# A change to a kernel

A Trainium2 kernel in raw Bass. Each change is traced through the code before it is run; then its result is given, and at the end why.

## The inputs

From the reference program:

~~~python
D_MODEL = 1024
BATCH = 1
SEQ = 256
DEPTH = 2
HEAD_DIM = 64
N_Q_HEADS = 8
N_KV_HEADS = 2
GQA_GROUP = N_Q_HEADS // N_KV_HEADS
ATTN_WIDTH = N_Q_HEADS * HEAD_DIM
KV_WIDTH = N_KV_HEADS * HEAD_DIM
QKV_COLS = ATTN_WIDTH + 2 * KV_WIDTH
CONV_WIDTH = D_MODEL - ATTN_WIDTH
IN_COLS = QKV_COLS + 3 * CONV_WIDTH
D_FF = 2752
BLOCK = 128
WINDOW = 128
N_BUCKETS = 32
MAX_DISTANCE = 128
GRID_W = 64
ROPE_THETA = 10000.0
SHORT_K = 3
HYENA_EMB = 33
HYENA_FILTER_WIDTH = 64
HYENA_MIN_DECAY = math.log(1e-2) / 0.3
HYENA_MAX_DECAY = math.log(1e-2) / 1.5
EPS = 1e-6
NEG_INF = -1e30
N_EVEN = (DEPTH + 1) // 2
N_ODD = DEPTH // 2
DEPTH_2 = 1
MEM_LEN = 256
LRU_WIDTH = 512
LRU_BLOCKS = 8
LRU_BLOCK = LRU_WIDTH // LRU_BLOCKS
CONV_WIDTH_2 = 4
LRU_C = 8.0
MLA_HEADS = 8
QK_NOPE = 64
QK_ROPE = 32
QK_HEAD = QK_NOPE + QK_ROPE
V_DIM = 64
Q_LORA = 256
KV_LORA = 128
MLA_WIDTH = MLA_HEADS * V_DIM
Q_BLOCK = 128
MIX_WIDTH = LRU_WIDTH + MLA_WIDTH
OFF_Y = LRU_WIDTH
MEM_HEADS = 4
def setup_inputs(seed=0):
    out = dict(first_inputs(seed))
    for name, value in second_inputs(seed + 1).items():
        if name != "x":
            out[name + "_2"] = value
    return out
def setup_inputs(seed=0):
    import zlib
    import numpy as np
    out = dict(_drawn_inputs(seed))
    spreads = {}
    factors = {'rel_table': 3.23,
     'norm_g': 3.282,
     'a_qk_g': 8.0,
     'a_sink': 8.0,
     'b_conv_b': 7.248,
     'c_qk_g': 8.0,
     'd_conv_b': 4.168,
     'd_f_b1': 4.389,
     'd_f_b2': 4.673,
     'd_f_b3': 3.906,
     'd_f_freq': 7.364,
     'lru_b_a_2': 64.0,
     'lru_b_i_2': 64.0,
     'q_a_norm_2': 2.679,
     'mla_q_norm_2': 3.827,
     'mla_k_norm_2': 2.885,
     'mem_attn_norm_2': 8.0,
     'mem_norm_2': 8.0,
     'mem_q_norm_2': 8.0,
     'mem_k_norm_2': 8.0,
     'ffn_conv_b_2': 64.0,
     'lru_conv_b_2': 3.65,
     'lru_out_norm_2': 4.334,
     'mla_out_norm_2': 4.944,
     'ffn_norm_2': 8.0}
    for name, (base, spread) in spreads.items():
        noise = np.random.default_rng([zlib.crc32(name.encode()), seed]).standard_normal(out[name].shape)
        drawn = base * np.exp(spread * noise) if base else spread * noise
        out[name] = __import__('jax').numpy.asarray(drawn.astype(out[name].dtype))
    for name, factor in factors.items():
        out[name] = (out[name] * factor).astype(out[name].dtype)
    return out
~~~

## The kernel

This version passes the check below. Parts that the changes do not touch are left out, as marked.

~~~python
import math
import numpy as np
import concourse.bass as bass
from concourse import mybir
ACT = mybir.ActivationFunctionType
ALU = mybir.AluOpType
AXX = mybir.AxisListType.X
F32 = mybir.dt.float32
F32R = mybir.dt.float32r
I32 = mybir.dt.int32
P = 128
S = 256
D = 1024
KD = D // P
HD = 64
NFF = 22
# ... lines 17 to 23 left out
PADL, PADR = 3, 3
# ... lines 25 to 33 left out
    at, out = 0, {}
# ... lines 35 to 38 left out
PARAM, N_PARAM = columns([
    ("b_mod", 144), ("norm_g", 48), ("a_qg", 1), ("a_kg", 1), ("c_qg", 1), ("c_kg", 1),
    ("sink", 8), ("bconv_w", 12), ("bconv_b", 4), ("dconv_w", 36), ("dconv_b", 12), ("skip", 4),
    ("f_b", 3), ("f_freq", 1), ("attn_norm", 8), ("lconv_w", 32), ("lconv_b", 8), ("l_ba", 8),
    ("l_bi", 8), ("l_lam", 8), ("qa_norm", 2), ("kva_norm", 1), ("mq_norm", 1), ("mk_norm", 1), ("mq_swap", 1), ("mk_swap", 1), ("mk_nope", 1),
    ("lru_norm", 4), ("mla_norm", 4), ("mem_attn_norm", 8), ("mem_norm", 8), ("memq_norm", 1),
# ... lines 45 to 51 stand in the diff
def mod_plan():
    slot = {i: i for i in range(HEAD_MODS)}
    slot.update({i: i % 4 for i in range(HEAD_MODS, 20)})
    slot.update({20: 0, 21: 4})
    slot.update({i: i % 4 for i in range(22, 34)})
    slot.update({i: 2 + i % 2 for i in range(34, 48)})
    ffns, rows = {}, {}
# ... lines 59 to 108 left out
ITEMS, UNITS = stream_plan()
# ... lines 110 to 127 left out
    def mark(self, family, *key, n=1):
        self.now[family] = self.now.get(family, 0) + n
        assert (family, key) not in self.found, (family, key)
        self.found[family, key] = self.now[family]
        return self.sem(family), n
    def at(self, family, *key):
        if self.known is not None:
            return self.sem(family), self.known[family, key]
        return self.sem(family), 1
def build(nc, stream, param_d, const_d, bias_d, filter_d, x_d, mem_d, pos_d, c_d, out_d, known):
    sig = Signals(nc, known)
    mark, at = sig.mark, sig.at
    def sb(name, cols, dt=F32):
# ... lines 141 to 144 left out
    par, con = sb("par", N_PARAM), sb("con", N_CONST)
# ... lines 146 to 155 left out
    PR = sb("PR", NPROJ * PW)[:, :].rearrange("p (c t) -> p c t", t=PW)
    pr_flat = PR.rearrange("p c t -> p (c t)")
    scr = sb("scr", 2 * ITEM)
    knorm, cond = sb("knorm", 8), sb("cond", D)
    modv = sb("modv", 144)
    adav = sb("adav", 2 * 3 * 16)[:, :].rearrange("p (i k c) -> p i k c", k=2, c=8)
    SG, GH, GL = chunks("SG", 2), chunks("GH", 2, F32R), chunks("GL", 2, F32R)
    hstd = sb("hstd", S)
# ... lines 164 to 166 left out
    V = att[:, 2048:3072].rearrange("p (t n) -> p t n", t=2)
    small = sb("small", 57)
    rates = sb("rates", 48)
    tmp = chunks("tmp", 2)
# ... lines 171 to 173 left out
    bank = [nc.alloc_psum_tensor(f"bank{b}", [P, 512], F32)[:, :] for b in range(8)]
# ... lines 175 to 183 left out
    lat = kf_flat[:, 0:4 * S].rearrange("p (c t) -> p c t", t=S)
    def prm(name, i=0, n=1, rows=P):
        a = PARAM[name][0] + i
        return par[0:rows, a:a + n]
    def cst(name, i=0, n=None, rows=P):
        a, w = CONST[name]
        return con[0:rows, a + i:a + i + (w if n is None else n)]
    def bst(name, rows=P):
# ... lines 192 to 196 left out
    ones = cst("ones")
    ident = cst("ident")
# ... lines 199 to 212 left out
        last = {}
        for u, (_, item, _) in enumerate(UNITS):
# ... lines 215 to 228 left out
    def raw(u):
        _, item, col = UNITS[u]
        return slot(item)[:, col:col + UNIT]
    def part(which, u, k, m=P):
# ... lines 233 to 239 left out
        return modv[:, a:a + 8]
    in_done = {8 * (3 * l + i) + 5: (l, i) for l in range(2) for i in range(3)}
    gate_done = {8 * (3 * l + i) + 7: (l, i) for l in range(2) for i in range(3)}
# ... lines 243 to 249 stand in the diff
    for l in range(2):
        for i in range(3):
            a, b = ada(l, i)
            NORMS["sub", l, i] = dict(src=X, n=KD, gain=a, shift=b, at=0)
    NORMS["attn2"] = dict(src=X, n=KD, gain=prm("attn_norm", 0, 8), shift=None, at=0)
    NORMS["ckv"] = dict(src=PR[:, 10:11, body], n=1, gain=prm("kva_norm"), shift=None, out=lat[:, 2:3, :], second=1)
    NORMS["lru"] = dict(src=PR[:, 4:8, body], n=4, gain=prm("lru_norm", 0, 4), shift=None, at=0,
# ... lines 257 to 263 left out
    def norm_sq(k, c):
        N = NORMS[k]
        return N["sq"][c] if "sq" in N else SQ[:, 4 * N.get("second", 0) + c, :]
    def norm_rstd(k):
        N = NORMS[k]
        return N["rstd"] if "rstd" in N else tmp[:, N.get("second", 0), :]
    def norm_stat(k):
        N = NORMS[k]
        e = N.get("second", 0)
        return N["stat"] if "stat" in N else bank[4 if k == "lru" else 6][:, e * S:(e + 1) * S]
    def normed(k, c):
        return ("normed" if "out" in NORMS[k] else "norm_low"), k, c
    def qk_chunks(n):
        return [PR[:, j, body] for j in range(n)]
    q96 = [MIX[0:96, h, :] for h in range(8)]
    k96_pairs = [PR[0:96, j:j + 2, body] for j in (12, 14, 16, 8)]
    k96 = [k96_pairs[h // 2][:, h % 2, :] for h in range(8)]
    q_rate = {a: rates[:, 0:2 * n].rearrange("p (t h) -> p h t", t=2) for a, n in (("m", 8), ("e", 4))}
# ... lines 282 to 298 stand in the diff
        return dict(q=PR[lo:lo + HD, h // 2, body], k=PR[lo:lo + HD, 4 + h // 4, body],
                    v=[V[:, t, HD * (h // 4):HD * (h // 4) + HD] for t in range(2)])
    def mla_head(h):
        return dict(q=q96[h], k=k96[h], v=[V[:, t, 64 * h:64 * h + 64] for t in range(2)])
    def mem_head(h):
        return dict(q=PR[:, h, body], k=MK[h], v=[MV[:, t, P * h:P * h + P] for t in range(2)])
    ATT = {
# ... lines 306 to 310 left out
    def score_bank(a, h):
        banks = ATT[a].get("score_banks", (4, 5))
# ... lines 313 to 320 left out
    def att_bank(a, c):
        banks = ATT[a].get("banks", (0, 1, 2, 3))
        return banks[c % len(banks)]
    def turn_bank(a, h):
        banks = ATT[a].get("turn", (6, 7))
# ... lines 326 to 378 left out
    def first_unit(name):
        return UNIT_AT[name, 0]
# ... lines 381 to 392 left out
    with nc.Block() as block:
        @block.sync
        def _(sp):
            sp.dma_start(cond[:, :], c_d.partition_broadcast(P)).then_inc(*mark("c_in", n=16))
            sp.dma_start(par[:, :], param_d).then_inc(*mark("par_in", n=16))
# ... lines 398 to 456 left out
        def _(pe):
            reader = {}
            def take(b, *who):
                if b in reader:
                    pe.wait_ge(*at(*reader[b]))
                reader[b] = who
# ... lines 463 to 488 left out
            def ffn(f):
# ... lines 490 to 525 left out
                def head_up(b, units):
# ... lines 527 to 533 left out
                    for a, u in units:
                        pe.wait_ge(*at(*low_of(u)))
                        for k in range(KD):
                            pe.matmul(b[:, a * S:(a + 1) * S], part(WL, u, k), XH[:, k, :], start=False, stop=False,
                                      skip_group_check=True)
# ... lines 539 to 545 left out
                def down(c):
# ... lines 547 to 551 left out
                    if c == NFF - 1 and f == 4:
                        pe.wait_ge(*at(*low_of(u)))
                        for m in range(KD):
                            for w, x in ((WH, GH), (WH, GL), (WL, GH)):
                                last = pe.matmul(out(m), part(w, u, m), x[:, c % 2, :], start=False, stop=(w is WL),
                                                 skip_group_check=True)
                            last.then_inc(*mark("ffn_out", f, m))
                        return
                    if c == NFF - 1:
# ... lines 561 to 563 left out
                        for m in range(KD):
                            before = pe.matmul(out(m), part(WL, p, m), GH[:, (c - 1) % 2, :], start=False, stop=False,
                                               skip_group_check=True)
                            if m == KD - 1:
                                before.then_inc(*mark("ffn_down", f, c - 1))
                            for w, x in ((WH, GH), (WH, GL), (WL, GH)):
                                last = pe.matmul(out(m), part(w, u, m), x[:, c % 2, :], start=False, stop=(w is WL),
                                                 skip_group_check=True)
# ... lines 572 to 581 left out
                    for m in range(KD):
                        if c == 0 and m % 2 == 0:
                            take(m // 2, "x_added", f"ffn{f}", m + 1)
                        pe.matmul(out(m), part(WH, u, m), GH[:, c % 2, :], start=(c == 0 and m % 2 == 0), stop=False,
                                  skip_group_check=True)
# ... lines 587 to 590 left out
                    for m in range(KD):
                        last = pe.matmul(out(m), part(WL, u, m), GH[:, c % 2, :], start=False, stop=False,
                                         skip_group_check=True)
# ... lines 594 to 637 left out
            def projection(name, high, low, order=None):
# ... lines 639 to 641 left out
                def passes(j, parts, ks=None, last_ks=True):
                    u = UNIT_AT[name, j // per]
                    blk, b = (j % per) * kc, proj_bank(name, j)
                    for p in parts:
# ... lines 646 to 652 left out
                        for k in (ks or range(kc)):
                            if j == 0 and p != "lh":
                                pe.wait_ge(*at(*(high(k) if p == "hh" else low(k))))
                            last = pe.matmul(bank[b][:, 0:S], part(w, u, blk + k), x[:, k, :],
                                             start=(opens and k == (ks or [0])[0]), stop=(p == parts[-1] and k == kc - 1),
                                             skip_group_check=True)
# ... lines 659 to 668 left out
            def unit(name, passes, j):
                passes(j, ["hh", "hl", "lh"]).then_inc(*mark("product", name, j))
            def proj(name, high, low, between=lambda j: None, groups=by_chunk):
                passes = projection(name, high, low, [k for g in groups for k in g or ()])
                proj_first(name, passes, groups)
                for j in range(2, PROJ[name]["n"]):
                    unit(name, passes, j)
# ... lines 676 to 700 stand in the diff
                    b = SWAP_BANK[k][i % len(SWAP_BANK[k])]
                    take(b, "turned_sin", k, j)
                    pe.wait_ge(*at("head_normed", k, j))
                    pe.matmul(bank[b][0:r, 0:S], swap, HEADS[k]["src"][j], start=True, stop=True)\
                        .then_inc(*mark("swapped", k, j))
            def attention(a, waits, fill=lambda h, k: None, lead=lambda: None):
                A = ATT[a]
# ... lines 708 to 826 left out
            for l in range(2):
# ... lines 828 to 833 left out
                proj(f"wout{l}", lambda k: ("mixed", a, k) if k < 4 else ("high_conv", l, k - 4),
                     lambda k: ("low_att", a, k) if k < 4 else ("low_conv", l, k - 4), between=norm_follows(("sub", l, 2)),
                     groups=((4, 5, 6, 0, 1, 2), (7, 3)))
# ... lines 837 to 842 left out
            uk = m[:, 2048:2560].rearrange("p (h n) -> p h n", h=8)
            uv = m[:, 2560:3072]
# ... lines 845 to 850 left out
            def q_pair(p):
# ... lines 852 to 855 left out
                for i in range(2):
                    cols = slice(i * S, (i + 1) * S)
                    for k in range(2):
                        last = pe.matmul(bank[4 + p][:, cols], uq[:, k, 2 * p + i, :], PR[:, 8 + k, body], start=(k == 0),
# ... lines 860 to 877 stand in the diff
                for t in range(2):
                    for k in range(2):
                        pe.matmul(bank[6][:, 16 + t:17 + t], lat[:, k, t * P:(t + 1) * P], ones[:, 0:1], start=(k == 0), stop=(k == 1))
            def q_stats(p):
                pe.wait_ge(*at("q_squared", p))
                for t in range(2):
                    for h in (2 * p, 2 * p + 1):
                        last = pe.matmul(bank[6][:, 8 * t + h:8 * t + h + 1], SQ[0:96, h, t * P:(t + 1) * P], ones[0:96, 0:1],
                                         start=True, stop=True)
# ... lines 887 to 909 stand in the diff
                    for c in range(4):
                        take(c, "lru_gate", d, g, c)
                        pe.wait_ge(*at("lru_in", d, c))
                        pe.matmul(bank[c][:, 0:S], w[:, d, g, c, :], LRU[d]["X"][:, c, :], start=True, stop=True)\
                            .then_inc(*mark("lru_product", d, g, c))
            def memory_value(i):
                u = UNIT_AT["wmv", i]
                for which, x, what in ((WH, MH, "high"), (WH, ML, None), (WL, MH, "low")):
                    if what:
                        pe.wait_ge(*(at("high", u) if what == "high" else at(*low_of(u))))
                    for t in range(2):
                        if i == 0 and what == "high":
                            take(t, "mv_copied", t)
                        for k in range(2):
                            kk = 2 * i + k
                            last = pe.matmul(bank[t], x[:, kk, t * P:(t + 1) * P], part(which, u, k, 512),
                                             start=(kk == 0 and what == "high"), stop=(kk == 7 and what == "low"),
                                             skip_group_check=True)
                last.then_inc(*mark("mv_used", i))
            def win2_and_attention():
# ... lines 930 to 935 left out
                norm("ckv")
                rope_of_key()
                unit("win2", passes, 5)
                for j in range(6, 10):
                    unit("win2", passes, j)
                for p in range(4):
                    q_pair(p)
# ... lines 943 to 965 stand in the diff
                        unit("wmk", memory, 2 + h)
                    if (h, k) in ((4, 1), (5, 1)):
                        memory_value(h - 4)
                attention("m", lambda h: [("rotated", h // 2), ("head_normed", "mk", h // 2), ("v_copied", 1)], fill=fill, lead=lead)
                memory_value(2)
                take(4, "stat_log", "lru")
# ... lines 972 to 994 left out
        def _(act):
            rstd_read, hstd_read = [], []
            sq_read, cursor = [], [0, 0]
            def split_to(last):
                while cursor[0] <= min(last, len(UNITS) - 1):
                    u = cursor[0]
                    act.wait_ge(*landed(UNITS[u][1]))
                    if u >= PARTS:
                        act.wait_ge(*at(*unit_used(u - PARTS)))
                    act.activation(part_all(WH, u), raw(u), ACT.Copy).then_inc(*mark("high", u))
                    cursor[0] += 1
            def load_table(func):
                act.activation(small[:, 24:25], prm("eps"), func).then_inc(*mark("table", cursor[1]))
# ... lines 1008 to 1013 left out
            def begin_squares(k):
                N = NORMS[k]
# ... lines 1016 to 1018 left out
            def square(k, c, waits):
                for w in waits(c):
                    act.wait_ge(*at(*w))
                act.activation(norm_sq(k, c), NORMS[k]["src"][:, c, :], ACT.Square).then_inc(*mark("squared", k, c))
            def load_rates():
                act.preload_act_table_set("natural_log_exp_and_others")
            def root(k):
                N = NORMS[k]
                act.wait_ge(*at("stat_sum", k))
                width = {2: 256, 1: 128, 4: 512, 8: 1024}[N["n"]]
# ... lines 1029 to 1035 left out
                act.activation(norm_rstd(k), norm_rstd(k), ACT.Exp, scale=-0.5).then_inc(*mark("stat_root", k))
            def highs(k):
                N = NORMS[k]
# ... lines 1039 to 1054 left out
            def ffn(f):
                split_to(up_units(f, 0)[1])
                for c in range(NFF):
                    act.wait_ge(*at("ffn_up", f, c))
                    if f == 4:
                        if c >= 2:
                            act.wait_ge(*at("g32", 4, c - 2))
                        for a in range(2):
                            col = a * NFF + c
                            last = act.activation(guc[:, c % 2, a, :], bank[4 + c % 2][:, a * S:(a + 1) * S], ACT.Identity,
                                                  bias=prm("fconv_b", col), scale=prm("fconv_w", 2 * NFF + col))
# ... lines 1066 to 1081 left out
            def start_step(c):
# ... lines 1083 to 1087 left out
                if c == 14:
                    act.wait_ge(*at("lam_abs"))
                    act.activation(rates[:, 0:8], rates[:, 32:40], ACT.Exp, scale=-1.0).then_inc(*mark("lam_exp"))
            def filter_step(c):
# ... lines 1092 to 1104 left out
                if c == 16:
                    act.wait_ge(*at("knorm_sum"))
                    act.activation(knorm[:, 4:8], bank[6][:, 0:4], ACT.Sqrt, bias=prm("eps")).then_inc(*mark("knorm_root"))
                if c in (17, 18):
                    spectrum(0, c - 17)
            def spectrum(a, f):
                act.wait_ge(*at("spectrum_sum", a, f))
                act.activation(KF[:, a, f, :], bank[SPECTRUM_BANK[a][f]], ACT.Copy).then_inc(*mark("spectrum", a, f))
            def copies(name, dst, ahead=PARTS - 1, between=lambda j: None):
# ... lines 1114 to 1116 left out
                for j in range(n):
                    if j % 2 == 0:
                        act.wait_ge(*at("product", name, j))
                        act.activation(dst(j), src_of(name, j), ACT.Copy).then_inc(*mark("act_copied", name, j))
                    split_to(min(u0 + j + PARTS, u0 + n - 1 + ahead))
                    between(j)
            def win1_copies():
                u0 = first_unit("win1")
                split_to(u0)
                for j in range(6):
                    if j == 4:
                        first_keys("win1")
                    else:
                        act.wait_ge(*at("product", "win1", j))
                        act.activation(proj_dst("win1", j), src_of("win1", j), ACT.Copy).then_inc(*mark("act_copied", "win1", j))
# ... lines 1132 to 1141 left out
            def first_keys(name):
                act.wait_ge(*at("product", name, 4))
                act.activation(PR[0:64, 4, body], src_of(name, 4)[0:64], ACT.Copy)
                act.activation(PR[64:P, 4, body], src_of(name, 4)[0:64], ACT.Copy).then_inc(*mark("act_copied", name, 4))
# ... lines 1146 to 1149 left out
            def middle_tap(j):
                i = WIN1_ORDER[j] - 6
                act.wait_ge(*at("product", "win1", j))
                act.activation(short_dst(j), src_of("win1", j), ACT.Identity, bias=prm("dconv_b", i),
                               scale=prm("dconv_w", 12 + i)).then_inc(*mark("middle_tap", j))
            def win1_with_head(h):
                units = {0: 13, 1: 14, 2: 15, 4: 16, 6: 17}
                if h == 2:
                    for t in range(2):
                        act.wait_ge(*at("z_turned", t))
                        act.activation(ZT[:, t, :], bank[CONV_BANK[t]], ACT.Copy).then_inc(*mark("z_copied", t))
# ... lines 1161 to 1163 left out
                if h == 3:
                    for c in range(4):
                        act.activation(VH[:, c, :], X1[:, c, :], ACT.Copy, scale=prm("skip", c)).then_inc(*mark("skipped", c))
# ... lines 1167 to 1182 left out
            def win0_copy(j):
                act.wait_ge(*at("product", "win0", j))
                act.activation(proj_dst("win0", j), src_of("win0", j), ACT.Copy).then_inc(*mark("act_copied", "win0", j))
# ... lines 1186 to 1209 left out
            def head_squares(k, waits):
                N = HEADS[k]
# ... lines 1212 to 1214 left out
                    act.wait_ge(*at(*w))
                sq_read.append(("head_sum", k))
                for j, s in enumerate(N["src"]):
# ... lines 1218 to 1233 stand in the diff
                ahead = len(A.get("score_banks", (4, 5)))
                def exps(h):
                    i = slot_of(a, h)
# ... lines 1237 to 1240 left out
                    if A["sink"]:
                        act.activation(stat_cols("sink", i), neg, ACT.Exp, bias=prm("sink", h)).then_inc(*mark("sink_exped", a, h))
                    for t in range(2):
                        src = sc[:, h % 2, t, :] if A["sink"] else bank[score_bank(a, h)][:, t * S:(t + 1) * S]
                        scale = 1.0 if A["sink"] else q_rate[a][:, h, t:t + 1] if a in q_rate else A["scale"]
                        last = act.activation(pr[i][:, t, :], src, ACT.Exp, bias=neg[:, t:t + 1], scale=scale, accum_out=den[:, t:t + 1])
                    last.then_inc(*mark("exped", a, h))
                def leave(h):
                    per = P // A["dv"]
                    if h % per == per - 1:
# ... lines 1251 to 1253 left out
                        act.activation(o, att_out(a, c), ACT.Copy).then_inc(*mark("mixed", a, c))
# ... lines 1255 to 1270 left out
            act.activation(cond[:, :], cond[:, :], ACT.Silu).then_inc(*mark("cond"))
# ... lines 1272 to 1290 left out
            act.activation(norm_rstd("mem"), norm_stat("mem"), ACT.Ln, bias=prm("eps"), scale=1.0 / D).then_inc(*mark("stat_log", "mem"))
            act.wait_ge(*at("stat_log", "mem"))
            act.activation(norm_rstd("mem"), norm_rstd("mem"), ACT.Exp, scale=-0.5).then_inc(*mark("stat_root", "mem"))
            def gates(d):
                for g in range(2):
                    for c in range(4):
                        act.wait_ge(*at("lru_product", d, g, c))
                        act.activation(LRU[d]["R" if g == 0 else "I"][:, c, :], bank[c][:, 0:S], ACT.Sigmoid,
                                       bias=prm("l_ba" if g == 0 else "l_bi", 4 * d + c)).then_inc(*mark("lru_gate", d, g, c))
            def rated(func, d, c, o, what):
                act.activation(o, LRU[d]["R"][:, c, :], func, scale=rates[:, 40 + 4 * d + c:41 + 4 * d + c]).then_inc(*mark(what, d, c))
            def evict(j):
# ... lines 1303 to 1305 left out
                if j < 2:
                    act.activation(lat[:, j, :], src, ACT.Square).then_inc(*mark("cq_squared", j))
                    act.activation(proj_dst("win2", j), src, ACT.Copy, scale=prm("qa_norm", j)).then_inc(*done)
                elif 4 <= j < 8:
                    act.activation(proj_dst("win2", j), src, ACT.Copy)
                    act.activation(LRU[0]["X"][:, c, :], src, ACT.Identity, bias=prm("lconv_b", c), scale=prm("lconv_w", 12 + c))
                    act.activation(LRU[1]["X"][:, c, :], src, ACT.Identity, bias=prm("lconv_b", 4 + c), scale=prm("lconv_w", 16 + c))\
                        .then_inc(*done)
                else:
                    act.activation(proj_dst("win2", j), src, ACT.Copy).then_inc(*done)
                if j == 2:
                    squares("ckv", lambda c: [("act_copied", "win2", 2)])
# ... lines 1318 to 1335 stand in the diff
                if j == 4:
                    highs("mem")
                if j == 10:
# ... lines 1339 to 1344 left out
                if j == 11:
# ... lines 1346 to 1348 left out
                    act.activation(rates[:, 0:16], rates[:, 0:16], ACT.Ln).then_inc(*mark("q_log"))
                    act.wait_ge(*at("q_log"))
                    act.activation(rates[:, 0:16], rates[:, 0:16], ACT.Exp, scale=-0.5).then_inc(*mark("q_root"))
# ... lines 1352 to 1365 left out
            def with_head(h):
# ... lines 1367 to 1381 left out
                if h == 3:
                    for d in range(2):
                        act.wait_ge(*at("lru_var", d))
                        act.activation(LRU[d]["A"], LRU[d]["A"], ACT.Sqrt, scale=-1.0).then_inc(*mark("lru_mult", d))
# ... lines 1386 to 1395 left out
            def memory_key(j):
                act.wait_ge(*at("product", "wmk", j))
                act.activation(MK[j], src_of("wmk", j), ACT.Copy).then_inc(*mark("act_copied", "wmk", j))
# ... lines 1399 to 1409 left out
            for t in range(2):
                act.wait_ge(*at("mv_used", 3))
                act.activation(MV[:, t, :], bank[t], ACT.Copy).then_inc(*mark("mv_copied", t))
# ... lines 1413 to 1415 left out
            for j in range(4):
                act.wait_ge(*at("product", "wmq", j))
                act.activation(SQ[:, j, :], src_of("wmq", j), ACT.Square).then_inc(*mark("e_squared", j))
                act.activation(proj_dst("wmq", j), src_of("wmq", j), ACT.Copy, scale=prm("memq_norm")).then_inc(*mark("act_copied", "wmq", j))
# ... lines 1420 to 1422 left out
            act.activation(rates[:, 0:8], bank[6][:, 0:8], ACT.Ln, bias=prm("eps"), scale=1.0 / P).then_inc(*mark("e_log"))
            act.wait_ge(*at("e_log"))
            act.activation(rates[:, 0:8], rates[:, 0:8], ACT.Exp, scale=-0.5).then_inc(*mark("e_root"))
# ... lines 1426 to 1429 left out
        def _(pool):
# ... lines 1431 to 1456 left out
                        step(pool.tensor_tensor(h, h, LRU[1]["I"][:, c, :], ALU.add))
# ... lines 1458 to 1464 left out
        def _(dve):
            steps, cursor = [0], [0]
            def link(ins):
                steps[0] += 1
                ins.then_inc(*mark("dve_step", steps[0]))
                dve.wait_ge(*at("dve_step", steps[0]))
            def split_to(last):
                while cursor[0] <= min(last, len(UNITS) - 1):
                    u = cursor[0]
                    if low_engine(u) == "dve":
                        dve.wait_ge(*at("high", u))
                        dve.tensor_tensor(part_all(WL, u), raw(u), part_all(WH, u).bitcast(F32), ALU.subtract)\
                            .then_inc(*mark("low_dve", u))
                    cursor[0] += 1
# ... lines 1479 to 1489 left out
            def norm_parts_of(k, between=None):
                N = NORMS[k]
# ... lines 1492 to 1499 left out
            def norm_scale(k, chunks):
                N = NORMS[k]
                for c in chunks:
                    o = N["out"][:, c, :] if "out" in N else norm_sq(k, c)
                    dve.scalar_tensor_tensor(o, N["src"][:, c, :], N["gain"][:, c:c + 1], norm_rstd(k),
                                             ALU.mult, ALU.mult).then_inc(*mark(*scaled(k, c)))
            def norm_lows(k):
                N = NORMS[k]
# ... lines 1508 to 1560 left out
            def ffn(f):
                split_to(up_units(f, 0)[1])
                for c in range(NFF):
# ... lines 1564 to 1584 left out
                    dve.tensor_tensor(G32, SG[:, c % 2, :], second, ALU.mult).then_inc(*mark("g32", f, c))
# ... lines 1586 to 1694 left out
                dve.tensor_copy(mh[:, 4 + c, :], MIX[:, 4 + c, :]).then_inc(*mark("high_conv", l, c))
                dve.wait_ge(*at("high_conv", l, c))
                dve.tensor_tensor(ml[:, 4 + c, :], MIX[:, 4 + c, :], mh[:, 4 + c, :].bitcast(F32), ALU.subtract)\
                    .then_inc(*mark("low_conv", l, c))
# ... lines 1699 to 1707 stand in the diff
                for i, j in list(enumerate(order))[first:first + n]:
                    s = HEADS[k]["src"][j]
                    dve.wait_ge(*at("swapped", k, j))
                    t = tmp[0:r, i % 2, :]
# ... lines 1712 to 1716 left out
            def attention(a, between=lambda h: None, after=lambda h: None, lead=lambda: None):
                A = ATT[a]
# ... lines 1719 to 1729 left out
                            ins = dve.scalar_tensor_tensor(sc[:, h % 2, t, :], b[:, t * S:(t + 1) * S], A["scale"],
                                                           rel[:, h, P * t:P * t + S][:, ::-1], ALU.mult, ALU.add)
# ... lines 1732 to 1740 left out
                            ins = dve.tensor_scalar(neg, mx, -A["scale"], None, ALU.mult)
# ... lines 1742 to 1776 left out
            dve.wait_ge(*at("cond"))
# ... lines 1778 to 1913 left out
            def lru_convs(c):
                dve.wait_ge(*at("act_copied", "win2", 4 + c))
                for k in range(1, 4):
                    for d in range(2):
                        o = LRU[d]["X"][:, c, :]
                        first, tap = (3 - k, 3 - k) if d == 0 else (PADL + k, k)
# ... lines 1920 to 1925 left out
            def q_rope(p):
                dve.wait_ge(*at("q_squared", p))
                gs = par[96:P, PARAM["mq_swap"][0]:PARAM["mq_swap"][0] + 1]
                for i in range(2):
                    cols = slice(i * S, (i + 1) * S)
                    dve.scalar_tensor_tensor(SG[64:96, i, :], bank[4 + p][96:P, cols], gs, mrope[96:P, 1, :], ALU.mult, ALU.mult)
                    ins = dve.scalar_tensor_tensor(q96[2 * p + i], bank[4 + p][0:96, cols], prm("mq_norm", rows=96), mrope[0:96, 0, :],
                                                   ALU.mult, ALU.mult)
# ... lines 1934 to 1943 left out
            for j in range(12):
# ... lines 1945 to 1947 left out
                if j in (1, 2):
                    norm_scale("mem", range(4 * j - 4, 4 * j))
                if j == 4:
# ... lines 1951 to 1962 stand in the diff
            for t in range(2):
                ins = dve.tensor_scalar(rates[:, 8 * t:8 * t + 8], sums[:, 8 * t:8 * t + 8], q_eps[:, t:t + 1], None, ALU.add)
            ins.then_inc(*mark("q_var"))
            dve.wait_ge(*at("q_root"))
# ... lines 1967 to 1972 stand in the diff
            def gated_input(d):
                L = LRU[d]
                dve.wait_ge(*at("lru_gate", d, 1, 3))
                link(dve.tensor_tensor(L["I"], L["I"], L["X"], ALU.mult))
# ... lines 1977 to 2029 left out
def put(out, table, name, value, i=0):
    value = np.asarray(value)
    a = table[name][0] + i
    out[:value.shape[0], a:a + value.shape[1]] = value
def constants():
    con = np.zeros((P, N_CONST), np.float32)
# ... lines 2036 to 2051 stand in the diff
    put(con, CONST, "swap", swap)
    put(con, CONST, "krswap", np.roll(np.eye(32), 16, 1))
    t, f = np.arange(S), np.arange(S)
    ang = np.pi * ((2 * f[None, :] + 1) * t[:, None] % 1024) / 512.0
    put(con, CONST, "cf", tiled(np.cos(ang)))
    put(con, CONST, "sf", tiled(np.sin(ang)))
# ... lines 2058 to 2062 left out
    rows = (np.arange(P) % 64) // 2
# ... lines 2064 to 2086 left out
def lay_out(i):
    f = {k: np.asarray(v) for k, v in i.items()}
    par = np.zeros((P, N_PARAM), np.float32)
# ... lines 2090 to 2092 left out
    for n, src in (("a", "a_qk_g"), ("c", "c_qk_g")):
# ... lines 2094 to 2096 left out
    for name, src in (("bconv_w", "b_conv_w"), ("bconv_b", "b_conv_b"), ("dconv_w", "d_conv_w"), ("dconv_b", "d_conv_b"),
                      ("skip", "d_skip"), ("attn_norm", "attn_norm_2"), ("lconv_w", "lru_conv_w_2"),
                      ("lconv_b", "lru_conv_b_2"), ("l_ba", "lru_b_a_2"), ("l_bi", "lru_b_i_2"), ("l_lam", "lru_lambda_2"),
                      ("qa_norm", "q_a_norm_2"), ("kva_norm", "kv_a_norm_2"), ("lru_norm", "lru_out_norm_2"),
                      ("mla_norm", "mla_out_norm_2"), ("mem_attn_norm", "mem_attn_norm_2"), ("mem_norm", "mem_norm_2"),
                      ("memq_norm", "mem_q_norm_2"), ("memk_norm", "mem_k_norm_2"), ("ffn_norm", "ffn_norm_2"),
# ... lines 2103 to 2109 left out
    for name, src in (("mq_swap", "mla_q_norm_2"), ("mk_swap", "mla_k_norm_2")):
# ... lines 2111 to 2117 left out
    con, bi, fi = constants()
# ... lines 2119 to 2126 left out
    def ffn(n, w1, w3, w2):
# ... lines 2128 to 2130 left out
        for j in range(NFF + 1):
            rows = [a[:, j].reshape(P, -1), b[:, j].reshape(P, -1)] if j < NFF else []
# ... lines 2133 to 2147 left out
        for g, src in enumerate(("lru_w_a_2", "lru_w_i_2")):
# ... lines 2149 to 2175 left out
    for _ in range(2):
# ... lines 2177 to 2184 left out
~~~

## The check

Each version is built for the chip and then run in the instruction-level simulator with its race detector on. The run must end, and the outputs must be finite and agree with the reference within bounds. A version can fail by a data race, a semaphore race, a deadlock, NaN or inf, wrong values, a read of memory that it has not written, or a refusal by the build. The simulator fills memory that was never written with NaN and refuses most reads of bytes that still belong to an earlier tile. The race detector takes semaphore waits and drains, with what follows from them, as order. Queue order serves between TensorE's matmuls and transposes, except in the row-tile case below; on another engine it does not order a compute instruction's write after an earlier compute instruction's read, whatever the distance. It also counts as data races, when nothing orders them, two engines on one PSUM bank and 32-partition quadrant, reads included; two matmuls from different row tiles of one tiling mode into one bank and quadrant; and two Pool instructions in which different Q7 cores both read or both write the same 16 partitions, the cores being counted from each operand's start partition. A wait on an engine's compute instruction covers its earlier compute instructions. Most reads of SBUF or PSUM bytes last written under another tensor's name are refused, padding included.

## Change 1, to the kernel above

~~~diff
--- before.py
+++ after.py
@@ -45,7 +45,7 @@
     ("memk_norm", 1), ("ffn_norm", 8), ("fconv_w", 3 * 2 * NFF), ("fconv_b", 2 * NFF),
     ("eps", 1), ("inv", 1), ("halfpi", 1)])
 CONST, N_CONST = columns([
-    ("ones", P), ("ident", P), ("ind2", 8 * 16), ("ind1", 8 * 16), ("indt", 8 * P), ("swap", P), ("krswap", 32),
+    ("ones", P), ("ident", P), ("ind2", 64), ("ind1", 64), ("indt", 4 * P), ("swap", P), ("krswap", 32),
     ("cf", 2 * S), ("sf", 2 * S), ("ci", 2 * S), ("si", 2 * S), ("cos", S), ("sin", S)])
 BIAS, N_BIAS = columns([("rel_table", 8), ("onehot", 512), ("mask", 512)])
 FILTER, N_FILTER = columns([("z", S), ("w1", 64), ("w2", 64), ("w3", 64), ("w4", 1024), ("decay", 2 * 512)])
@@ -243,7 +243,7 @@
     memt = scr[:, 4 * S:(4 + KD) * S].rearrange("p (c t) -> p c t", t=S)
     body = slice(PADL, PADL + S)
     MK = [PR[:, 10, body], PR[:, 11, body], SG[:, 0, :], SG[:, 1, :]]
-    k_sq = [x.rearrange("p (c t) -> p c t", t=S) for x in (cond[:, 0:512], cond[:, 512:1024])] + [SG, tmp]
+    k_sq = [cond[:, S * p:S * (p + 1)] for p in range(4)]
     def ada(l, i):
         return adav[:, 3 * l + i, 0, :], mod_cols(l, i, 0)
     NORMS = {}
@@ -282,17 +282,33 @@
     q_neg = {a: rates[:, 16:16 + 2 * n].rearrange("p (t h) -> p h t", t=2) for a, n in (("m", 8), ("e", 4))}
     q_eps = rates[:, 32:34]
     kr = tmp[64:96, 0, :]
+    key_bank, value_bank = (4, 5, 0, 1), (7, 3)
+    def key_pair(p):
+        return bank[key_bank[p]][:, 0:S]
     HEADS = {
-        "a": dict(rows=P, width=64, src=qk_chunks(6), gain=[prm("a_qg")] * 4 + [prm("a_kg")] * 2, ind="ind2", base=0),
-        "c": dict(rows=P, width=64, src=qk_chunks(6), gain=[prm("c_qg")] * 4 + [prm("c_kg")] * 2, ind="ind2", base=0),
-        "mk": dict(rows=96, width=96, src=k96, base=64, stat=7),
-        "memk": dict(rows=P, width=P, src=MK, gain=[prm("memk_norm")] * 4, ind="ind1", base=64, stat=7),
+        "a": dict(rows=P, width=64, src=qk_chunks(6), gain=[prm("a_qg")] * 4 + [prm("a_kg")] * 2, ind="ind2",
+                  banks=(4, 5, 6, 7), sums=bank[6][:, 0:S], stat=6),
+        "c": dict(rows=P, width=64, src=qk_chunks(6), gain=[prm("c_qg")] * 4 + [prm("c_kg")] * 2, ind="ind2",
+                  banks=(4, 5, 6, 7), sums=bank[6][:, 0:S], stat=6),
+        "mk": dict(rows=96, width=96, src=k96, banks=(4, 5, 6, 7), sums=bank[4][:, 0:S], stat=4),
+        "memk": dict(rows=P, width=P, src=MK, gain=[prm("memk_norm")] * 4, ind="ind1",
+                     banks=(4, 5, 7), sums=bank[7][:, 0:S], stat=7),
     }
     def head_sq(k, j):
         N = HEADS[k]
         return SQ[0:N["rows"], j, :]
-    def head_bank(k, j):
-        return bank[HEADS[k].get("bank", 4) + j // 2]
+    def head_place(k, j):
+        banks = HEADS[k]["banks"]
+        return j % len(banks), j // len(banks)
+    def head_rows(k, j):
+        g, _ = head_place(k, j)
+        return slice(32 * g, 32 * (g + 1))
+    def last_spread(k, j):
+        n = len(HEADS[k]["banks"])
+        return j + n if j + n < len(HEADS[k]["src"]) else j
+    def spread_out(k, j):
+        g, i = head_place(k, j)
+        return bank[HEADS[k]["banks"][g]][0:HEADS[k]["rows"], i * S:(i + 1) * S]
     ROPES = {"c": (cst("cos"), cst("sin"), cst("swap"), P)}
     def gqa_head(h):
         lo = HD * (h % 2)
@@ -676,25 +692,26 @@
                     between(j)
             def head_sum(k):
                 N = HEADS[k]
-                r, n, o = N["rows"], len(N["src"]), N["base"]
-                b = N.get("stat", 6)
-                take(b, "head_log", k)
+                n, groups = len(N["src"]), len(N["banks"])
+                take(N["stat"], "head_log", k)
                 pe.wait_ge(*at("head_squared", k))
                 for j in range(n):
-                    last = pe.matmul(bank[b][o:o + 16, 0:S], cst(N["ind"], 16 * j, 16, r), head_sq(k, j),
-                                     start=(j == 0), stop=(j == n - 1))
+                    first = 30 - 2 * head_place(k, j)[1] if N["ind"] == "ind2" else 31 - head_place(k, j)[1]
+                    last = pe.matmul(N["sums"][head_rows(k, j)], cst(N["ind"], first, 32), head_sq(k, j),
+                                     start=(j < groups), stop=(j + groups >= n), skip_group_check=True)
                 last.then_inc(*mark("head_sum", k))
             def head_spread(k):
                 N = HEADS[k]
-                r, o = N["rows"], N["base"]
                 pe.wait_ge(*at("head_rstd", k))
                 for j in range(len(N["src"])):
-                    b = head_bank(k, j)
-                    if j % 2 == 0:
-                        take(N.get("bank", 4) + j // 2, "head_normed", k, j + 1)
-                    a = CONST["indt"][0] + P * j
-                    pe.matmul(b[0:r, (j % 2) * S:(j % 2 + 1) * S], con[o:o + 16, a:a + r], hstd[o:o + 16, :],
-                              start=True, stop=True).then_inc(*mark("head_spread", k, j))
+                    g, i = head_place(k, j)
+                    if i == 0:
+                        take(N["banks"][g], "head_normed", k, last_spread(k, j))
+                    pe.matmul(spread_out(k, j), spreader(head_rows(k, j), i if N["ind"] == "ind2" else 2 + i),
+                              hstd[head_rows(k, j), :], start=True, stop=True).then_inc(*mark("head_spread", k, j))
+            def spreader(rows, which, m=P):
+                a = CONST["indt"][0] + P * which
+                return con[rows, a:a + m]
             def rope(k):
                 cos, sin, swap, r = ROPES[k]
                 for i, j in enumerate(ROPE_ORDER[k]):
@@ -860,18 +877,13 @@
                                          stop=(k == 1))
                 last.then_inc(*mark("q_product", p))
             def k_pair(p):
-                take(4 + p % 2, "k_copied", p)
+                take(key_bank[p], "k_even", p)
                 if p == 0:
                     pe.wait_ge(*at("normed", "ckv", 0))
-                for i in range(2):
-                    cols = slice(i * S, (i + 1) * S)
-                    last = pe.matmul(bank[4 + p % 2][0:64, cols], uk[:, 2 * p + i, :], lat[:, 2, :], start=True, stop=True)
-                last.then_inc(*mark("k_product", p))
+                pe.matmul(key_pair(p), uk[:, 2 * p:2 * p + 2, :], lat[:, 2, :], start=True, stop=True).then_inc(*mark("k_product", p))
             def values(t):
-                take(7, "v_copied", t)
-                if t == 0:
-                    pe.wait_ge(*at("normed", "ckv", 0))
-                pe.matmul(bank[7], lat[:, 2, t * P:(t + 1) * P], uv, start=True, stop=True).then_inc(*mark("v_product", t))
+                take(value_bank[t], "v_copied", t)
+                pe.matmul(bank[value_bank[t]], lat[:, 2, t * P:(t + 1) * P], uv, start=True, stop=True).then_inc(*mark("v_product", t))
             def cq_stats():
                 take(6, "q_var")
                 pe.wait_ge(*at("cq_squared", 1))
@@ -887,23 +899,28 @@
                 if p == 3:
                     last.then_inc(*mark("q_stat"))
             def k_sums():
-                take(7, "head_log", "mk")
+                take(4, "head_log", "mk")
+                pe.wait_ge(*at("k_odd", 0))
                 pe.wait_ge(*at("k_squared", 3))
                 pe.wait_ge(*at("kr_squared"))
-                for h in range(8):
-                    pe.matmul(bank[7][64:80, 0:S], cst("ind1", 16 * h, 16, 64), k_sq[h // 2][0:64, h % 2, :], start=(h == 0), stop=False)
-                pe.matmul(bank[7][64:80, 0:S], ones[0:32, 0:16], lat[0:32, 3, :], start=False, stop=True)\
-                    .then_inc(*mark("head_sum", "mk"))
+                sums = HEADS["mk"]["sums"]
+                for p in range(4):
+                    pe.matmul(sums[32 * p:32 * (p + 1)], cst("ind2", 30, 32), k_sq[p], start=True, stop=False, skip_group_check=True)
+                for p in range(4):
+                    last = pe.matmul(sums[32 * p:32 * (p + 1)], ones[0:32, 0:32], lat[0:32, 3, :], start=False, stop=True,
+                                     skip_group_check=True)
+                last.then_inc(*mark("head_sum", "mk"))
             def k_spread():
                 pe.wait_ge(*at("head_rstd", "mk"))
-                for h in range(8):
-                    b = 4 + h // 2
-                    if h % 2 == 0:
-                        take(b, "head_normed", "mk", h // 2)
-                    a = CONST["indt"][0] + P * h
-                    ins = pe.matmul(bank[b][0:96, (h % 2) * S:(h % 2 + 1) * S], con[64:80, a:a + 96], hstd[64:80, :], start=True, stop=True)
-                    if h % 2 == 1:
-                        ins.then_inc(*mark("head_spread", "mk", h))
+                pe.wait_ge(*at("k_odd", 3))
+                for i in range(2):
+                    for p in range(4):
+                        if i == 0:
+                            take(4 + p, "head_normed", "mk", p)
+                        rows = slice(32 * p, 32 * (p + 1))
+                        ins = pe.matmul(bank[4 + p][0:96, i * S:(i + 1) * S], spreader(rows, 2 + i, 96), hstd[rows, :], start=True, stop=True)
+                        if i == 1:
+                            ins.then_inc(*mark("head_spread", "mk", 2 * p + 1))
             def lru_products(d):
                 pe.wait_ge(*landed(("lru", 0)))
                 for g in range(2):
@@ -943,23 +960,19 @@
                 lru_products(0)
                 lru_products(1)
                 unit("win2", passes, 10)
-                k_pair(0)
-                k_pair(1)
+                for p in range(4):
+                    k_pair(p)
                 cq_stats()
-                q_stats(0)
-                q_stats(1)
                 values(0)
-                k_pair(2)
-                q_stats(2)
-                k_pair(3)
-                q_stats(3)
                 values(1)
                 k_sums()
+                for p in range(4):
+                    q_stats(p)
                 unit("win2", passes, 11)
                 k_spread()
                 memory = projection("wmk", *norm_parts("mem"))
+                unit("wmk", memory, 0)
                 def lead():
-                    unit("wmk", memory, 0)
                     unit("wmk", memory, 1)
                 def fill(h, k):
                     if (h, k) in ((0, 2), (1, 1)):
@@ -1218,16 +1231,15 @@
                     last = act.activation(head_sq(k, j), s, ACT.Square)
                 last.then_inc(*mark("head_squared", k))
             def head_root(k):
-                o = HEADS[k]["base"]
+                n = 32 * len(HEADS[k]["banks"])
                 act.wait_ge(*at("head_sum", k))
                 for w in hstd_read[-1:]:
                     act.wait_ge(*at(*w))
                 hstd_read.append(("head_spread", k, len(HEADS[k]["src"]) - 1))
-                a = PARAM["eps"][0]
-                act.activation(hstd[o:o + 16, :], bank[HEADS[k].get("stat", 6)][o:o + 16, 0:S], ACT.Ln, bias=par[o:o + 16, a:a + 1],
+                act.activation(hstd[0:n, :], HEADS[k]["sums"][0:n], ACT.Ln, bias=prm("eps", rows=n),
                                scale=1.0 / HEADS[k]["width"]).then_inc(*mark("head_log", k))
                 act.wait_ge(*at("head_log", k))
-                act.activation(hstd[o:o + 16, :], hstd[o:o + 16, :], ACT.Exp, scale=-0.5).then_inc(*mark("head_rstd", k))
+                act.activation(hstd[0:n, :], hstd[0:n, :], ACT.Exp, scale=-0.5).then_inc(*mark("head_rstd", k))
             def attention(a, between=lambda h: None):
                 A = ATT[a]
                 n = len(A["heads"])
@@ -1318,18 +1330,18 @@
                 if j == 3:
                     act.wait_ge(*at("act_copied", "win2", 3))
                     act.activation(lat[0:32, 3, :], PR[0:32, 11, body], ACT.Square).then_inc(*mark("kr_squared"))
-            def pair(p, rows):
-                return bank[4 + p % 2][0:rows, :].rearrange("p (h t) -> p h t", h=2)
             def keys_and_values():
                 for p in range(4):
                     act.wait_ge(*at("k_product", p))
-                    act.activation(k_sq[p][0:64], pair(p, 64), ACT.Square).then_inc(*mark("k_squared", p))
-                    act.activation(k96_pairs[p][0:64], pair(p, 64), ACT.Copy, scale=prm("mk_nope", rows=64)).then_inc(*mark("k_copied", p))
+                    act.activation(k_sq[p], key_pair(p), ACT.Square).then_inc(*mark("k_squared", p))
+                for p in range(4):
+                    act.activation(k96_pairs[p][0:64, 0, :], key_pair(p)[0:64], ACT.Copy).then_inc(*mark("k_even", p))
+                for t in range(2):
+                    act.wait_ge(*at("v_product", t))
+                    act.activation(V[:, t, :], bank[value_bank[t]], ACT.Copy).then_inc(*mark("v_copied", t))
+                for p in range(4):
                     rated(ACT.Tanh, 0, p, LRU[0]["A"][:, p, :], "lru_tanh")
-                    if p % 2 == 1:
-                        t = p // 2
-                        act.wait_ge(*at("v_product", t))
-                        act.activation(V[:, t, :], bank[7], ACT.Copy).then_inc(*mark("v_copied", t))
+                split_to(first_unit("wmk"))
             u0 = first_unit("win2")
             split_to(u0)
             for j in range(12):
@@ -1699,9 +1711,8 @@
             def head_scale(k):
                 N = HEADS[k]
                 for j, s in enumerate(N["src"]):
-                    dve.wait_ge(*at("head_spread", k, j | 1))
-                    dve.scalar_tensor_tensor(s, s, N["gain"][j], head_bank(k, j)[0:N["rows"], (j % 2) * S:(j % 2 + 1) * S],
-                                             ALU.mult, ALU.mult).then_inc(*mark("head_normed", k, j))
+                    dve.wait_ge(*at("head_spread", k, last_spread(k, j)))
+                    dve.scalar_tensor_tensor(s, s, N["gain"][j], spread_out(k, j), ALU.mult, ALU.mult).then_inc(*mark("head_normed", k, j))
             def rope(k, first=0, n=8):
                 cos, sin, _, r = ROPES[k]
                 order = ROPE_ORDER[k]
@@ -1951,12 +1962,18 @@
                     key_rope()
                 if j == 5:
                     norm("ckv")
+                if j == 4:
+                    q_gain = prm("mq_norm", rows=96)
+                    link(dve.tensor_tensor(q_gain, q_gain, prm("mk_nope", rows=96), ALU.mult))
                 if 5 <= j < 9:
                     lru_convs(j - 5)
                 if j == 8:
                     norm_lows("mem")
             for p in range(4):
                 q_rope(p)
+            for p in range(4):
+                dve.wait_ge(*at("k_product", p))
+                dve.tensor_copy(k96_pairs[p][0:64, 1, :], key_pair(p)[64:P]).then_inc(*mark("k_odd", p))
             dve.wait_ge(*at("q_stat"))
             sums = bank[6]
             link(dve.tensor_scalar(q_eps, sums[:, 16:18], 96 * EPS / 256, 96 * EPS * EPS, ALU.mult, ALU.add))
@@ -1967,6 +1984,8 @@
             link(dve.tensor_scalar(rates[:, 16:32], rates[:, 0:16], -1.0, None, ALU.mult))
             for p in range(4):
                 dve.wait_ge(*at("kr_copied", p))
+                dve.wait_ge(*at("k_even", p))
+                dve.wait_ge(*at("k_odd", p))
                 dve.wait_ge(*at("head_spread", "mk", 2 * p + 1))
                 dve.tensor_tensor(k96_pairs[p], k96_pairs[p], bank[4 + p][0:96, :].rearrange("p (h t) -> p h t", h=2), ALU.mult)\
                     .then_inc(*mark("head_normed", "mk", p))
@@ -2036,16 +2055,16 @@
     bi, fi = np.zeros((32, N_BIAS), np.float32), np.zeros((P, N_FILTER), np.float32)
     put(con, CONST, "ones", np.ones((P, P)))
     put(con, CONST, "ident", np.eye(P))
-    ind2, ind1 = np.zeros((P, 8, 16)), np.zeros((P, 8, 16))
-    for j in range(8):
-        ind2[:64, j, 2 * j] = ind2[64:, j, 2 * j + 1] = 1
-        ind1[:, j, j] = 1
-    put(con, CONST, "ind2", ind2.reshape(P, -1))
-    put(con, CONST, "ind1", ind1.reshape(P, -1))
-    indt = np.zeros((P, 8 * P))
-    indt[:16] = ind2.transpose(2, 1, 0).reshape(16, -1)
-    indt[64:80] = ind1.transpose(2, 1, 0).reshape(16, -1)
-    put(con, CONST, "indt", indt)
+    ind2, ind1 = np.zeros((P, 64)), np.zeros((P, 64))
+    ind2[:64, 30] = ind2[64:, 31] = 1
+    ind1[:, 31] = 1
+    put(con, CONST, "ind2", ind2)
+    put(con, CONST, "ind1", ind1)
+    indt = np.zeros((4, 32, 4, P))
+    for i in range(2):
+        indt[:, 2 * i, i, :64] = indt[:, 2 * i + 1, i, 64:] = 1
+        indt[:, i, 2 + i] = 1
+    put(con, CONST, "indt", indt.reshape(P, -1))
     swap = np.zeros((P, P))
     for i in range(0, P, 2):
         swap[i + 1, i], swap[i, i + 1] = -1, 1
~~~

### Trace

1. Hunks in order.
 - Constants: `ind2` and `ind1` shrink to 64 columns, `indt` to 512.
 - `k_sq` becomes four `[128, 256]` slices of `cond`.
 - New `key_bank = (4, 5, 0, 1)`, `value_bank = (7, 3)`, `key_pair(p)`. `HEADS` gains `banks`, `sums`, `stat`, with the helpers `head_place`, `head_rows`, `last_spread`, `spread_out`.
 - PE `head_sum` and `head_spread` use 32-row groups; `spreader` is new.
 - `k_pair` is one matmul with M = 128; `values` uses banks 7 and 3.
 - `k_sums` writes bank 4 by quadrants; `k_spread` reads `hstd` by quadrants.
 - The PE call order changes, and `unit("wmk", memory, 0)` moves out of `lead`.
 - ACT `head_root` covers up to 128 rows. `keys_and_values` makes `k_squared`, then `k_even`, then V, then the tanh.
 - DVE `head_scale` waits on `last_spread`; `mq_norm` is multiplied by `mk_nope`; `k_odd` copies are added; the final key scaling has two more waits.
 - The host constants are rebuilt.

2. Are the indicator columns right? For `ind2` with i = 0, `first` = 30, so columns 30 and 31 land on rows 0 and 1. With i = 1, `first` = 28 and they land on rows 2 and 3. The last column touched is 61, within 64. For `ind1`, `first` = 31 - i puts the one on row i. The host sets `indt[:, 2 * i, i, :64]` and `indt[:, 2 * i + 1, i, 64:]`, which match planes 0 and 1. `indt[:, i, 2 + i] = 1` matches planes 2 and 3. The reshape of (4, 32, 4, 128) gives (128, 512), the declared width. The arithmetic agrees.

3. Do start flags lose sums? For "a", j = 0..3 start in quadrants 0..3 and j = 4, 5 accumulate in quadrants 0 and 1. For "memk", j = 0, 1, 2 start and j = 3 accumulates in quadrant 0. The Trainium skill's PSUM page gives the zero region as bank by written quadrants, so a start in quadrant 1 leaves quadrant 0 alone. Unused rows sum to zero, and Ln with the `eps` bias keeps them finite; they then multiply zeros in `indt`. No NaN arises here.

4. Do row tiles meet in one bank during spreading? Row group g writes only `banks[g]`: for "a", j = 0 and 4 go to bank 4, j = 1 and 5 to bank 5, j = 2 to bank 6, j = 3 to bank 7. For "mk", row group p writes bank 4 + p. Bank 6 also held the sums for "a", but `pe.wait_ge(*at("head_rstd", k))` follows the Ln that read them. One row tile per bank settles it.

5. Is `head_scale` ordered? Chunk 0 waits for spread 4, the last write in bank 4, and chunk 1 waits for 5. Chunks 2 and 3 wait for themselves, the only writes in their banks. `take` records the same last chunk as reader. The `hstd` rows are rewritten only after the previous last spread, by `hstd_read[-1:]`; for "mk" that key is 7, marked at p = 3, i = 1. Those waits cover the reuse.

6. Is the key product legal? `uk[:, 2 * p:2 * p + 2, :]` has 2 × 64 = 128 stationary columns, and the output is 256 fp32 columns, half a bank. Head 2p is on partitions 0..63 and head 2p+1 on 64..127. All four lie in distinct banks 4, 5, 0, 1. Shape and size fit.

7. Who reads those products? ACT runs `act.wait_ge(*at("k_product", p))` and then `act.activation(k_sq[p], key_pair(p), ACT.Square)`, which reads all 128 partitions, quadrants 0 to 3. It later reads partitions 0..63 for `k_even`. DVE runs `dve.wait_ge(*at("k_product", p))` and then `dve.tensor_copy(k96_pairs[p][0:64, 1, :], key_pair(p)[64:P])`, which reads quadrants 2 and 3 of the same bank. Is the square ordered against the copy?

8. Trip p = 0, bank 4. After PE increments `k_product`, ACT may start the square and DVE may start the copy. The wait shown before the DVE copy names PE only; neither `k_squared` nor `k_even` is waited there. On the ACT side no `k_odd` wait stands before the square. The earlier DVE work, `q_rope(p)`, waits for `q_squared`, which ACT made before the key squares, so it cannot imply them. PE's `k_product` 0 precedes ACT's square 0 and carries no news of it.

9. Trip p = 2, bank 0: `k_product` 2 depends on earlier bank readers, not on square 2. Trip p = 3, bank 1: `k_product` 3 is again the producer of the data that both engines read. Could a later `k_product` imply an earlier square? `k_pair(1)` to `k_pair(3)` take other banks and wait for their own previous readers, and even such a path would leave p = 3 open. The two reads share quadrants 2 and 3 unordered on every trip.

10. Does read against read matter? The Trainium skill's PSUM page says two engines on the same bank and quadrant collide, ScalarE read with VectorE read included, and that colliding readers mostly get wrong data. The check counts the same pair as a data race. `k_even` against `k_odd` is harmless, because partitions 0..63 and 64..127 are different quadrants. The faulty pair is `k_squared` with `k_odd`.

11. Do later waits close it? `k_sums` waits for `k_odd` 0 and `k_squared` 3, and `k_spread` for `k_odd` 3. Those order PE's reuse of the banks after both readers, and leave the readers unordered with each other. The final DVE waits on `k_even` and `k_odd` come after the copies as well.

12. Is there a wait cycle? `k_sums` needs ACT's squares and DVE's copy 0, and both follow from `k_product`. `q_stats` follows `k_sums`, while the DVE copies stand before the `q_stat` wait. ACT's V copies need `values`, issued before `k_sums`. The printed edges form no cycle.

13. Is the folded gain sound? `q_gain` is multiplied by `mk_nope` over 96 rows, where the key copy formerly used 64. Whether rows 64..95 of `mk_nope` hold ones is set in left-out lines, so this stays an open values risk. The in-place write is linked before `q_rope`.

14. Weighing: the constants, spreads and bank reuse hold on the printed lines. The unordered ACT square and DVE copy on banks 4, 5, 0 and 1, quadrants 2 and 3, are in the code on every schedule and are met before any output comparison. The gain rows are a lesser, undecided risk. The forecast is a reported PSUM data race at `k_squared` and `k_odd`.

Verdict before the run: it fails with a data race (chance of passing: 6 in 100).

### Result

The version failed with a data race.

~~~text
PsumBankConflict: PSUM bank conflict (core 0): Activation READ(bank4) and the earlier DVE READ(bank4) both use PSUM bank 4, partitions 64-95, and nothing orders them: the earlier instruction is DVE instruction #1425 and engine Activation is only synchronized with DVE instructions through #1404.
Prior Instruction I-18125 : DVE TensorCopy wait:S[k_product]>=1 out=[dt.float32@PR_set+3409:[[4978, 64], [1, 256]]] in=[dt.float32@bank4_set+32768:[[512, 64], [1, 256]]]  update:S[k_odd]++1
Current Instruction I-14820 : ACT Activation wait:S[k_product]>=1 out=[dt.float32@cond_set:[[1024, 128], [1, 256]]] in=[dt.float32@bank4_set:[[512, 128], [1, 256]], 0, 1, 0] func=ActivationFunctionType.Square  update:S[k_squared]++1
~~~

## Why change 1 failed

Another version passed the same check. Against the failing version:

~~~diff
--- before.py
+++ after.py
@@ -971,8 +971,8 @@
                 unit("win2", passes, 11)
                 k_spread()
                 memory = projection("wmk", *norm_parts("mem"))
-                unit("wmk", memory, 0)
                 def lead():
+                    unit("wmk", memory, 0)
                     unit("wmk", memory, 1)
                 def fill(h, k):
                     if (h, k) in ((0, 2), (1, 1)):
@@ -1341,7 +1341,6 @@
                     act.activation(V[:, t, :], bank[value_bank[t]], ACT.Copy).then_inc(*mark("v_copied", t))
                 for p in range(4):
                     rated(ACT.Tanh, 0, p, LRU[0]["A"][:, p, :], "lru_tanh")
-                split_to(first_unit("wmk"))
             u0 = first_unit("win2")
             split_to(u0)
             for j in range(12):
@@ -1972,7 +1971,7 @@
             for p in range(4):
                 q_rope(p)
             for p in range(4):
-                dve.wait_ge(*at("k_product", p))
+                dve.wait_ge(*at("k_squared", p))
                 dve.tensor_copy(k96_pairs[p][0:64, 1, :], key_pair(p)[64:P]).then_inc(*mark("k_odd", p))
             dve.wait_ge(*at("q_stat"))
             sums = bank[6]
~~~

The DVE loop runs `dve.wait_ge(*at("k_product", p))` and then copies `key_pair(p)[64:P]`. ACT, also after `k_product`, runs `act.activation(k_sq[p], key_pair(p), ACT.Square)`, which reads all 128 partitions.

For p = 0 both read bank 4, and partitions 64 to 127 are common. In the message the DVE `TensorCopy` came first. ACT's `Square` then read the bank while ACT was synchronized with DVE only through #1404, and the copy is #1425. The first shared quadrant, 64-95, is reported. The trips on banks 5, 0 and 1 have the same code, but no message names them.

The deciding rule is stated by the check and by the Trainium skill's PSUM page: two engines may not use one bank and quadrant at once, reads included.

The kernel before the change had only ACT reading the key products, through `pair(p, 64)`, so no such pair existed.

The repair line `dve.wait_ge(*at("k_squared", p))` puts the copy after the square, and through it after the product. That is a cure. `k_even` reads partitions 0 to 63, which are other quadrants. The moved `unit("wmk", memory, 0)` and the dropped `split_to` do not touch this pair.

A chip is exposed too: the skill reports `PSUM_COLLISION`, status 1004 and mostly wrong data when ScalarE and VectorE reads overlap. Whether they overlap here is not run.

The trace in hindsight. The forecast was right. Steps 7 to 9 decided it, with the copy against the square on quadrants 2 and 3, and step 10 gave the rule. 

Step 8's claim that ACT made `q_squared` before the key squares rests on left-out lines; the message agrees that nothing ordered the pair.

Step 13 left the values of `mk_nope` in rows 64 to 95 open. The passing version keeps that multiplication, so its values are within the bounds. The passing version also supports the sums and spreads of steps 2 to 5 and the key shape of step 6. Step 12's claim of no cycle stays unsettled for the failing order, since the passing version moves the `wmk` unit back.

To carry over. When a change splits the evacuation of one PSUM bank between ScalarE and VectorE, list every read of the bank by partition quadrant and look for a wait between any two of different engines that share one; a common wait on the matmul does not order the readers.
